# A change to a kernel

A Trainium2 kernel in raw Bass. Each change is traced through the code before it is run; then its result is given, and at the end why.

## The inputs

From the reference program:

~~~python
D_MODEL = 1024
BATCH = 1
SEQ = 256
DEPTH = 2
DEC_BATCH = 8
DEC_SEQ = 1
PAST_LEN = 1024
PAGE_SIZE = 128
BRANCH_W = D_MODEL // 2
HEAD_DIM = 64
ROPE_THETA = 500000.0
EPS = 1e-6
NEG = -1e30
FORCE = 1e9
Q_BLOCK = 128
HG_HEADS = 4
HG_K = BRANCH_W // HG_HEADS
HG_V = BRANCH_W // HG_HEADS
HG_CHUNK = 64
DSA_HEADS = BRANCH_W // HEAD_DIM
DSA_KV_HEADS = 2
IDX_HEADS = 8
IDX_DIM = 64
DSA_TOPK = 256
NSA_HEADS = BRANCH_W // HEAD_DIM
NSA_KV_HEADS = 2
CMP_BLOCK = 32
CMP_STRIDE = 16
CMP_HIDDEN = HEAD_DIM
SEL_BLOCK = 64
SEL_TOPN = 16
WINDOW = 512
DSA_KV_W = DSA_KV_HEADS * HEAD_DIM
NSA_KV_W = NSA_KV_HEADS * HEAD_DIM
IN_SPLITS = (
    HG_HEADS * HG_K, HG_HEADS * HG_K, HG_HEADS * HG_V, BRANCH_W,
    DSA_HEADS * HEAD_DIM, DSA_KV_W, DSA_KV_W, IDX_HEADS * IDX_DIM, IDX_DIM, IDX_HEADS, BRANCH_W,
    NSA_HEADS * HEAD_DIM, NSA_KV_W, NSA_KV_W, NSA_KV_W, NSA_KV_W, NSA_KV_W, NSA_KV_W, NSA_HEADS * 3, BRANCH_W,
    D_MODEL, D_MODEL, D_MODEL,
)
def setup_inputs(seed: int = 0) -> dict:
    key = jax.random.key(seed)
    ks = jax.random.split(key, 20)
    nrm = lambda k, shape, scale: scale * jax.random.normal(k, shape, jnp.float32)
    n_pages = PAST_LEN // PAGE_SIZE
    n_used = DEC_BATCH * n_pages
    n_phys = n_used + (n_used + 3) // 4
    page_table = jax.random.permutation(ks[2], n_phys)[:n_used].reshape(DEC_BATCH, n_pages).astype(jnp.int32)
    wc = min(WINDOW, PAST_LEN)
    return {
        'x_prompt': nrm(ks[0], (BATCH, SEQ, D_MODEL), 1.0),
        'x_sample': nrm(ks[1], (DEC_BATCH, DEC_SEQ, D_MODEL), 1.0),
        'cache_kv': nrm(ks[3], (DEPTH, n_phys, PAGE_SIZE, CACHE_W), 1.0),
        'page_table': page_table,
        'state_win': nrm(ks[4], (DEPTH, DEC_BATCH, wc, WIN_W), 1.0),
        'state_hgrn': nrm(ks[5], (DEPTH, DEC_BATCH, HG_HEADS, HG_K, HG_V), 0.3),
        'norm_g': 1.0 + nrm(ks[6], (DEPTH, D_MODEL), 0.02),
        'w_in': nrm(ks[7], (DEPTH, D_MODEL, IN_COLS), D_MODEL ** -0.5),
        'hgrn_lb_logits': nrm(ks[8], (DEPTH, HG_HEADS * HG_K), 0.5),
        'hgrn_onorm_g': 1.0 + nrm(ks[9], (DEPTH, HG_HEADS * HG_V), 0.02),
        'dsa_qk_norm_g': 1.0 + nrm(ks[10], (DEPTH, 2, HEAD_DIM), 0.02),
        'dsa_idx_k_norm_g': 1.0 + nrm(ks[11], (DEPTH, IDX_DIM), 0.02),
        'nsa_qk_norm_g': 1.0 + nrm(ks[12], (DEPTH, 4, HEAD_DIM), 0.02),
        'nsa_cmp_pe': nrm(ks[13], (DEPTH, 2, CMP_BLOCK, HEAD_DIM), 0.1),
        'nsa_cmp_w1': nrm(ks[14], (DEPTH, 2, CMP_BLOCK * HEAD_DIM, CMP_HIDDEN), (CMP_BLOCK * HEAD_DIM) ** -0.5),
        'nsa_cmp_b1': nrm(ks[15], (DEPTH, 2, CMP_HIDDEN), 0.01),
        'nsa_cmp_w2': nrm(ks[16], (DEPTH, 2, CMP_HIDDEN, HEAD_DIM), CMP_HIDDEN ** -0.5),
        'w_branch': nrm(ks[17], (DEPTH, 3, BRANCH_W, D_MODEL), BRANCH_W ** -0.5),
        'w_out': nrm(ks[18], (DEPTH, D_MODEL, D_MODEL), D_MODEL ** -0.5),
    }
def setup_inputs(seed=0):
    import zlib
    import numpy as np
    out = dict(_drawn_inputs(seed))
    spreads = {}
    factors = {'hgrn_onorm_g': 5.776,
     'dsa_qk_norm_g': 7.088,
     'dsa_idx_k_norm_g': 6.094,
     'nsa_qk_norm_g': 4.405,
     'nsa_cmp_pe': 5.228,
     'nsa_cmp_b1': 43.758}
    for name, (base, spread) in spreads.items():
        noise = np.random.default_rng([zlib.crc32(name.encode()), seed]).standard_normal(out[name].shape)
        drawn = base * np.exp(spread * noise) if base else spread * noise
        out[name] = jnp.asarray(drawn.astype(out[name].dtype))
    for name, factor in factors.items():
        out[name] = (out[name] * factor).astype(out[name].dtype)
    return out
~~~

## The kernel

This version passes the check below. Parts that the changes do not touch are left out, as marked.

~~~python
import numpy as np
import concourse.bass as bass
from concourse import mybir
from contextlib import ExitStack
F32 = mybir.dt.float32
I32 = mybir.dt.int32
ALU = mybir.AluOpType
ACT = mybir.ActivationFunctionType
AXX = mybir.AxisListType.X
D = 1024
LP = 256
NS = 8
LT = LP + NS
# ... lines 14 to 18 left out
HD = 64
NH = 8
KD = D // 128
# ... lines 22 to 116 left out
def constants():
# ... lines 118 to 131 left out
    for b in (0, HD):
# ... lines 133 to 141 left out
    q, k = p[:, None], np.arange(LP)[None, :]
# ... lines 143 to 149 left out
    c["chunk_reset"][:] = (np.arange(LP) % 64 != 0)
# ... lines 151 to 162 left out
def branch_gate_rows():
    m = np.zeros((24, 3, 4, 128), np.float32)
    for h in range(NH):
        for c in range(3):
            m[h * 3 + c, c, h % 4, (h // 4) * HD:(h // 4 + 1) * HD] = 1
    return m.reshape(24, 12 * 128)
def hybrid_step(nc, x_prompt, x_sample, cache_kv, page_table, state_win, state_hgrn, norm_g, w_in,
                hgrn_lb_logits, hgrn_onorm_g, dsa_qk_norm_g, dsa_idx_k_norm_g, nsa_qk_norm_g, nsa_cmp_pe,
                nsa_cmp_w1, nsa_cmp_b1, nsa_cmp_w2, w_branch, w_out, const, gate_rows,
                y_prompt, y_sample, p_rows, p_win, p_hgrn, s_rows, s_win, s_hgrn):
    ctx = ExitStack()
    with ctx:
        def sb(name, shape, dt=F32):
            return ctx.enter_context(nc.sbuf_tensor(name, shape, dt))
        def sem(name):
            return ctx.enter_context(nc.semaphore(name))
        ctx.enter_context(nc.allow_non_contiguous_dma(reason="gains and biases of a few hundred elements"))
        cst = sb("cst", [128, NCONST])
        xT = sb("xT", [128, KD, LT])
# ... lines 182 to 184 left out
        w2 = sb("w2", [HD, 3, 128])
# ... lines 186 to 202 left out
        gains_row, norm_row = small_row[64:71, 0:HD], small_row[32:32 + KD, :]
        pe_row = small_row[0:CB, :].rearrange("p (a d) -> p a d", a=2)
        gho = sb("gho", [128, 4])
        peT = sb("peT", [128, 2, CB])
        b1 = sb("b1", [128, 2])
# ... lines 208 to 242 left out
        ikst = at(14112, 2, NPG, 2 * HD)
# ... lines 244 to 252 left out
        E_ = at(18208, 4, LP)
        D_ = at(19232, 4, LP)
        M_ = at(20256, 2, 1024)
        cb = at(22304, 4, LP)
        kT = at(23360, 4, LT)
        fT = at(24416, 4, LT)
        AT = at(25472, 3, 4, 128)
        SX = (at(18208, 2, 512), at(19232, 2, 1024))
        PT = (at(21280, 2, 512), at(16128, 2, 1024))
        OC = at(22816, 3, 4, LP)
        SC = at(25888, 2, NH, NCP)
        XP = at(12192, 2, ST, 2 * NPB + 2)
        hB = at(12736, 2, 2 * NPB + 2)[0:HD]
        hS = at(12804, 2, 2 * NPB + 2)[0:HD]
        hidP = at(26368, 2, 2 * NPB)[0:HD]
        ckP = at(26432, 16)
        cvP = at(26448, 128)
        PTC = at(10656, NH, LP)
# ... lines 271 to 278 left out
        hbd = at(24576, 8, NCS)[0:HD]
        hsd = at(25080, 8, NCS)[0:HD]
        hid = at(25584, 2, 2, 2, NCS)[0:HD]
# ... lines 282 to 302 left out
        xr = at(24000, 2, D)
        xsr = at(26048, D)[0:NS]
# ... lines 305 to 309 left out
        ident, head_ones, ones, rot = K("ident"), K("head_ones"), K("ones"), K("rot")
        lvl = K("levels").rearrange("p (l t) -> p l t", l=8).bitcast(I32)
        causal = K("causal")
        ps = ctx.enter_context(nc.psum_tensor("ps", [128, 8, 512], F32))
        all_steps = []
        class Steps:
# ... lines 316 to 323 left out
                return r * self.n + (self.steps.index(step) + 1)
            def mark(self, step):
                assert self.steps[self.done % len(self.steps)] == step, (step, self.steps, self.done)
# ... lines 327 to 333 stand in the diff
        page_in = [[sem(f"page_in{i}{e}") for e in range(2)] for i in range(4)]
        win_in, rows_out, hg_out, hs_out, y_out, win_out = ([sem(f"win_in{i}") for i in range(2)], sem("rows_out"), sem("hg_out"), sem("hs_out"), sem("y_out"),
                                                    sem("win_out"))
# ... lines 337 to 339 left out
        nx_p = Steps("nx_p", [f"xT {k}" for k in range(KD)])
        nx_v = Steps("nx_v", [f"x {k}" for k in range(KD)])
# ... lines 342 to 366 left out
        hg_p = Steps("hg_p", ["a diag"] + [f"a {i}" for i in range(8)] + ["o", "kfT", "kd", "sfin", "qk", "od", "kv 0", "odT", "kv 1", "ss"])
# ... lines 368 to 391 left out
        dx_v = Steps("dx_v", [f"x {b}" for b in range(NS)])
        dx_p = Steps("dx_p", [f"x {b}" for b in range(NS)])
        ga_p = Steps("ga_p", [f"b {a} {d}" for a in range(3) for d in range(KD)] + [f"o {i}" for i in range(KD)])
# ... lines 395 to 400 stand in the diff
        eight = [slice(32 * h, 32 * h + NS) for h in range(4)]
        all4 = slice(0, 96 + NS)
        quarter = [slice(32 * h, 32 * h + 32) for h in range(4)]
        seq_cols = slice(LP, LT)
# ... lines 405 to 411 left out
        def slab_sources(name, l):
            v = slab_view(name)
            wl = w_in[bass.ds(l, 1), :, :].rearrange("a (k p) c -> p (a k) c", k=KD)
# ... lines 415 to 430 left out
            if name[0] == "b":
                wb = w_branch[bass.ds(l, 1), a, :, 512 * i:512 * i + 512]
# ... lines 433 to 436 left out
            wo = w_out[bass.ds(l, 1), :, 256 * i:256 * i + 256]
# ... lines 438 to 442 left out
        def key_and_selected(pg, c):
            return bass.AP(pg.tensor, pg[:, c:c + 128].offset, [pg.ap[0], [576, 2], [1, 128]], runtime_checks=pg.runtime_checks)
# ... lines 445 to 447 left out
        def page_rows(l, page):
            return cache_kv[bass.ds(l, 1), bass.ds(page, 1), :, :].rearrange("a b p c -> p (a b) c")[:, 0]
        def load_index_keys(engine, l, pair, pages):
            u = pair % 2
            engine.wait_ge(skey_p.sem, skey_p(l, f"T {pair - 2}") if pair >= 2 else skey_p.before(l, f"T {pair + 2}"))
            for i in range(NPG):
                for h in range(2):
                    if (2 * pair + h, i) in pages:
                        engine.dma_start(ikst[:, u, i, h * HD:h * HD + HD], page_rows(l, pages[2 * pair + h, i])[:, 256:320])\
# ... lines 457 to 473 left out
        def window_values(engine, l, s):
            sw = state_win[l, s].rearrange("(t p) c -> p t c", t=4)
            engine.dma_start(Vw[:, s, :, :], sw[:, :, 128:256]).then_inc(v_in[1], 16)
# ... lines 477 to 496 stand in the diff
                l1 = bass.ds(l, 1)
                def send(name):
# ... lines 499 to 518 left out
                            sp.dma_start(lbl[:, i, :], hgrn_lb_logits[i].rearrange("(h k) -> k h", h=4)).then_inc(lb_in, 16)
                        sp.dma_start(pt[:, :], page_table.rearrange("(o a) b -> o (a b)", o=1)).then_inc(pages_in, 16)
                if l == 0:
# ... lines 522 to 527 stand in the diff
                for name in BACK[3:]:
                    send(name)
                load_index_keys(sp, l, 2, pages)
# ... lines 531 to 534 left out
                for h in range(4):
                    sp.dma_start(S[:, :, h, :], state_hgrn[l1, :, h].rearrange("a s k v -> k (a s) v")).then_inc(S_in, 16)
                for name in GATES[3:] + STREAM[len(SLABS):len(SLABS) + 3]:
                    send(name)
                for kv in range(2):
                    for k in range(2):
                        sp.dma_start(w1[:, kv, :, k * HD:k * HD + HD],
                                     nsa_cmp_w1[l, kv].rearrange("(k t q) c -> k q t c", k=2, t=ST)[k]).then_inc(w1_in, 16)
# ... lines 543 to 553 left out
                for s in range(NS):
# ... lines 555 to 558 left out
                    sw = state_win[l1, bass.ds(s, 1), :, :].rearrange("a b (t p) c -> p (a b t) c", t=4)
# ... lines 560 to 577 left out
            for t in range(2):
                sp.wait_ge(y_a.sem, y_a(0, f"y {t}"))
                sp.wait_ge(y_v.sem, y_v(0, f"y {t}"))
                for i in range(2):
                    sp.dma_start(y_prompt[0, i * 128:i * 128 + 128, t * 512:t * 512 + 512], xr[:, i, t * 512:t * 512 + 512]).then_inc(y_out, 16)
            sp.wait_ge(y_v.sem, y_v(0, "ys"))
            sp.dma_start(y_sample.rearrange("s o d -> s (o d)"), xsr).then_inc(y_out, 16)
            sp.wait_ge(y_out, 80)
        @block.gpsimd
        def _(pool):
            nc.gpsimd.memset(w2[:, :, :], 0.0)
# ... lines 589 to 595 left out
            for l in range(DEPTH):
                l1 = bass.ds(l, 1)
# ... lines 598 to 604 left out
                for t in range(2):
                    pool.dma_start(one(p_rows[l1, 0, t * 128:t * 128 + 128, :]), row[:, t, :]).then_inc(rows_out, 16)
                    pool.dma_start(one(p_win[l1, 0, t * 128:t * 128 + 128, :]), wrow[:, t, :]).then_inc(rows_out, 16)
                pool.dma_start(one(s_rows[l1, :, 0, :]), row[0:NS, 2, :]).then_inc(rows_out, 16)
                pool.dma_start(one(s_win[l1, :, WIN - 1, :]), wrow[0:NS, 2, :]).then_inc(rows_out, 16)
                pool.dma_start(s_win[l1, :, 0:WIN - 1, :].rearrange("a s w c -> (a s) w c"),
                               state_win[l1, :, 1:WIN, :].rearrange("a s w c -> (a s) w c")).then_inc(win_out, 16)
                pool.wait_ge(hg_a.sem, hg_a(l, "sfin"))
                pool.dma_start(p_hgrn[l1, 0].rearrange("a h k v -> k (a h) v"), cb[:, :, 0:128]).then_inc(hg_out, 16)
                pool.wait_ge(hg_v.sem, hg_v(l, "sn 1"))
                pool.dma_start(s_hgrn[l1].rearrange("a s h k v -> k (a s) h v"), S[:, :, :, :]).then_inc(hs_out, 16)
                for u, h2 in enumerate(halves):
                    for kv, z in enumerate((Z_NCK, Z_NCV)):
                        for g, h in enumerate(halves):
                            nc.gpsimd.tensor_copy(XP[h2, kv, :, g * NPB:(g + 1) * NPB],
                                                  Z[h, z, 0:LP].rearrange("p (n t u) -> p t n u", t=ST, u=2)[:, :, :, u])
                        nc.gpsimd.tensor_copy(XP[h2, kv, :, 2 * NPB:], peT[h2, kv, :].rearrange("p (k t u) -> p t k u", t=ST, u=2)[:, :, :, u])
# ... lines 622 to 650 left out
        @block.tensor
        def _(pe):
            mm = nc.tensor.matmul
# ... lines 654 to 660 stand in the diff
                last = mm(ps[:, 6, 0:LT], ones, SQX[:, k, :], start=(k == 0), stop=(k == KD - 1))
                if k == KD - 1:
# ... lines 663 to 676 stand in the diff
                    slot, use, dmas = SLOT_AT[name]
                    v = slab_view(name)
                    pe.wait_ge(slab_in[slot], (l * SLOT_DMAS[slot] + dmas) * 16)
                    jobs = SLAB_OF[name][2]
                    for j, job in enumerate(jobs):
                        if only not in (None, j):
                            continue
# ... lines 684 to 691 left out
                        else:
# ... lines 693 to 699 left out
                            if job[1] == "hv":
# ... lines 701 to 705 left out
                                continue
# ... lines 707 to 742 left out
                for t in range(3):
                    n = 128 if t < 2 else NS
                    cols = slice(t * 128, t * 128 + n)
                    for z, r, o, b in ((Z_DK, 128, 0, 0), (Z_IK, HD, 128, 0), (Z_NCK, 128, 192, 0), (Z_NCV, 128, 320, 0),
                                       (Z_NSK, 128, 0, 1), (Z_NWK, 128, 128, 1)):
                        last = nc.tensor.transpose(ps[0:n, 2 + 2 * t + b, o:o + r], Z[0:r, z, cols], ident[0:r, 0:r])
                last.then_inc(rows_p.sem, rows_p.mark("rows"))
                pe.wait_ge(rows_a.sem, rows_a(l, "rows"))
                for t in range(2):
                    last = nc.tensor.transpose(ps[:, 2, t * NH:t * NH + NH], Z[0:NH, Z_IW, t * 128:t * 128 + 128], ident[0:NH, 0:NH])
# ... lines 753 to 755 left out
                mm(ps[0:NS, 3, 64:128], Z[0:HD, Z_IK, seq_cols], QF[0:HD, 0, :], start=True, stop=True)
# ... lines 757 to 776 left out
                for pair in range(4):
# ... lines 778 to 782 left out
                    for i in range(NPG):
                        last = nc.tensor.transpose(ps[:, 2 + 2 * u + i // 4, (i % 4) * 128:(i % 4) * 128 + 128], ikst[:, u, i, :], ident)
# ... lines 785 to 821 left out
                for i in range(8):
# ... lines 823 to 825 left out
                    if i < 7:
                        if i:
                            pe.wait_ge(hg_v.sem, hg_v(l, f"a {i - 2}" if i >= 2 else "a diag"))
# ... lines 829 to 835 stand in the diff
                    last.then_inc(hg_p.sem, hg_p.mark(f"a {i}"))
                    project(*next(gates))
                project(*next(gates))
# ... lines 839 to 842 left out
                for h in range(4):
                    c = slice(h * 128, h * 128 + 128)
                    mm(ps[:, 6, c], HV[:, 0, c], AT[:, 0, h, :], start=True, stop=True)
                    mm(ps[:, 7, c], HV[:, 0, c], AT[:, 2, h, :], start=True, stop=False)
                    last = mm(ps[:, 7, c], HV[:, 1, c], AT[:, 1, h, :], start=False, stop=True)
# ... lines 848 to 851 left out
                for t in range(2):
                    for h in range(4):
                        last = nc.tensor.transpose(ps[:, 2 + t, h * 128:h * 128 + 128], kf[:, h, t * 128:t * 128 + 128], ident)
                last.then_inc(hg_p.sem, hg_p.mark("kfT"))
                for h in range(4):
                    last = mm(ps[eight[h], 5, 0:128], kT[:, h, seq_cols], ident, start=True, stop=True)
# ... lines 858 to 879 left out
                def outer(i):
                    for h in range(4):
                        last = mm(ps[:, (2, 3, 6, 7)[h], :], HK[eight[h], :], VD[eight[h], 4 * i:4 * i + 4, :], start=True, stop=True)
                    last.then_inc(hg_p.sem, hg_p.mark(f"kv {i}"))
# ... lines 884 to 886 left out
                nc.tensor.transpose(ps[:, 4, all4], od[all4], ident[all4, all4]).then_inc(hg_p.sem, hg_p.mark("odT"))
# ... lines 888 to 912 left out
                for a in range(3):
                    for t in range(2):
                        for g in range(2):
# ... lines 916 to 919 left out
                            for kb in range(t + 1):
                                for j in range(4):
                                    last = nc.tensor.transpose(ps[:, (g, 2 + 2 * g + kb)[t], j * 128:j * 128 + 128], x[:, j, kb * 128:kb * 128 + 128], ident)
# ... lines 923 to 940 left out
                pe.wait_ge(w1_in, l * 64 + 64)
                for kv in range(2):
                    for t in range(ST):
                        last = mm(ps[:, kv, 0:2 * NPB + 2], w1[:, kv, t, :], XP[:, kv, t, :], start=(t == 0), stop=(t == ST - 1))
# ... lines 945 to 950 stand in the diff
                last.then_inc(cp_p.sem, cp_p.mark("out 0"))
                pe.wait_ge(cp_a.sem, cp_a(l, "hid 1"))
                for g in range(2):
                    last = mm(ps[0:NCP, 5, g * HD:(g + 1) * HD], hidP[:, 1, g * NPB:g * NPB + NCP], w2[:, 2, 0:HD], start=True, stop=True)
# ... lines 955 to 967 left out
                for t in range(2):
                    for h in range(NH):
                        last = nc.tensor.transpose(ps[0:NCP, h // 2, (h % 2) * 256 + t * 128:(h % 2) * 256 + t * 128 + 128], SC[:, t, h, :], ident)
# ... lines 971 to 1004 left out
                def compress(g, part):
                    kv = part // 2
                    for t in range(4 * (part % 2), 4 * (part % 2) + 4):
                        last = mm(ps[:, 7, kv * 256:(kv + 1) * 256], w1[:, kv, t, :], cT[:, g % 2, kv, t, :], start=(t == 0), stop=(t == ST - 1))
                    if part == 3:
                        last.then_inc(dc_p.sem, dc_p.mark(f"h {g}"))
                def compressed(g):
                    pe.wait_ge(dc_a.sem, dc_a(l, f"hid {g}"))
                    for x in range(2):
                        mm(ps[:, 7, 0:2 * NCS], w2[:, x, :], hid[:, 0, x].rearrange("p b n -> p (b n)"), start=(x == 0), stop=(x == 1))
                    for b in range(2):
                        for x in range(2):
                            o = 128 + 128 * b + HD * x
                            last = mm(ps[0:NCS, 7, o:o + HD], hid[:, 1, x, b, :], w2[:, 2, 0:HD], start=True, stop=True)
                    last.then_inc(dc_p.sem, dc_p.mark(f"w {g}"))
                for w in range(NW):
# ... lines 1021 to 1025 left out
                    if j < 4:
# ... lines 1027 to 1030 left out
                        for bank, cols in ((kb, (0, 384)), (kb + 1, (128, 256))):
                            for a, c in enumerate(cols):
                                for i in range(2):
                                    o = a * 256 + i * 128
                                    last = nc.tensor.transpose(ps[:, bank, o:o + 128], kst[:, u % 4, i, c:c + 128], ident)
                    else:
                        pe.wait_ge(win_in[s % 2], (l * 4 + s // 2 + 1) * 16)
                        for t in range(4):
                            last = nc.tensor.transpose(ps[:, kb, t * 128:t * 128 + 128], kws[:, s % 2, t, :], ident)
# ... lines 1040 to 1071 left out
                nc.tensor.transpose(ps[0:NCS, 4, 0:ROWS], sc4[0:ROWS, 0:NCS], ident[0:ROWS, 0:ROWS]).then_inc(dc_p.sem, dc_p.mark("t cmp"))
# ... lines 1073 to 1084 left out
                for i in range(8):
                    nc.tensor.transpose(ps[:, 2 + 4 * (i // 4), (i % 4) * 128:(i % 4) * 128 + 128], SS[:, i * 128:i * 128 + 128], ident)
                for i in range(4):
                    nc.tensor.transpose(ps[:, 4, i * ROWS:(i + 1) * ROWS], SW[0:ROWS, i * 128:i * 128 + 128], ident[0:ROWS, 0:ROWS])
                nc.tensor.transpose(ps[0:NS, 4, 256:384], dr[:, 24:24 + NS], ident)
                nc.tensor.transpose(ps[0:NS, 4, 384:448], dr[0:ROWS, 32:32 + NS], ident[0:ROWS, 0:ROWS]).then_inc(dc_p.sem, dc_p.mark("PT"))
# ... lines 1091 to 1108 left out
                nc.tensor.transpose(ps[:, 6, 0:128], so[:, 0, :], ident)
                for a in range(2):
                    last = nc.tensor.transpose(ps[:, 6, 128 + a * ROWS:128 + (a + 1) * ROWS], so[0:ROWS, 1 + a, :], ident[0:ROWS, 0:ROWS])
# ... lines 1112 to 1129 left out
                def rows_again(k):
                    pe.wait_ge(nx_v.sem, nx_v(l + 1, f"x {k}"))
                    c = slice((k % 4) * 128, (k % 4) * 128 + 128)
                    for t in range(2):
                        last = nc.tensor.transpose(ps[:, 4 + 2 * t + k // 4, c], xT[:, k, t * 128:t * 128 + 128], ident)
                    last.then_inc(y_p.sem, y_p.mark(f"y {k}"))
                for d in range(KD):
                    v = arrived(f"o{d // 2}")
                    if d >= 4:
                        pe.wait_ge(nx_v.sem, nx_v(l + 1, f"x {d - 4}"))
# ... lines 1140 to 1146 left out
                    if not ends and d >= 2:
                        sum_squares(l + 1, d - 2)
# ... lines 1149 to 1159 left out
        def _(act):
# ... lines 1161 to 1167 left out
            for l in range(DEPTH):
                for k in range(KD):
                    act.wait_ge(nx_v.sem, nx_v(l, f"x {k}"))
                    A(SQX[:, k, :], xT[:, k, :], ACT.Square).then_inc(norm_a.sem, norm_a.mark(f"sq {k}"))
# ... lines 1172 to 1262 left out
                A(D_, fT[:, :, 0:LP], ACT.Ln).then_inc(hg_a.sem, hg_a.mark("ln"))
# ... lines 1264 to 1280 left out
                copy(AT[:, 2, :, :], ps[:, 6, :].rearrange("p (h t) -> p h t", h=4)).then_inc(hg_a.sem, hg_a.mark("far"))
# ... lines 1282 to 1336 left out
                for kv in range(2):
                    act.wait_ge(cp_p.sem, cp_p(l, f"h {kv}"))
                    copy(hB[:, kv, :], ps[HD:128, kv, 0:2 * NPB + 2]).then_inc(cp_a.sem, cp_a.mark(f"hb {kv}"))
                silu_gates(slice(2, 3))
                for kv in range(2):
                    act.wait_ge(cp_v.sem, cp_v(l, f"sum {kv}"))
                    A(hidP[:, kv, :], hS[:, kv, 0:2 * NPB], ACT.Silu, bias=hbias[0:HD, kv:kv + 1]).then_inc(cp_a.sem, cp_a.mark(f"hid {kv}"))
                take(2)
                for kv in range(2):
                    act.wait_ge(cp_p.sem, cp_p(l, f"out {kv}"))
                    if kv == 0:
# ... lines 1348 to 1350 left out
                    last.then_inc(cp_a.sem, cp_a.mark(f"out {kv}"))
# ... lines 1352 to 1362 left out
                def shift(g):
                    act.wait_ge(dc_p.sem, dc_p(l, f"h {g}"))
                    copy(hbd, ps[HD:128, 7, :].rearrange("p (x n) -> p x n", x=8)[:, :, 1:]).then_inc(dc_a.sem, dc_a.mark(f"hb {g}"))
                def hidden(g):
                    act.wait_ge(dc_v.sem, dc_v(l, f"sum {g}"))
                    for kv in range(2):
                        last = A(hid[:, kv].rearrange("p g b n -> p (g b) n"), hsd[:, 4 * kv:4 * kv + 4, :], ACT.Silu, bias=hbias[0:HD, kv:kv + 1])
# ... lines 1370 to 1431 left out
            for t in range(2):
                act.wait_ge(y_p.sem, y_p(0, f"y {4 * t + 3}"))
                copy(xr[:, 0, t * 512:t * 512 + 512], ps[:, 4 + t, :]).then_inc(y_a.sem, y_a.mark(f"y {t}"))
        @block.vector
        def _(ve):
            TT, TS, STT, TC = nc.vector.tensor_tensor, nc.vector.tensor_scalar, nc.vector.scalar_tensor_tensor, nc.vector.tensor_copy
# ... lines 1438 to 1445 left out
            ve.memset(tkv[:, :], 0.0)
            for q, h in enumerate(quarter):
                ve.memset(sgn[h, :], -1.0 if q in (1, 2) else 1.0)
# ... lines 1449 to 1455 stand in the diff
                for h in halves:
                    TC(gains[h, :], ps[0:HD, 7, 64:71])
                    for a, r in enumerate(halves):
                        TC(peT[h, a, :], ps[r, 7, 0:CB])
                ve.drain().then_inc(norm_v.sem, norm_v.mark("small"))
            def lower_bounds():
# ... lines 1462 to 1465 left out
                TT(lbl[:, 0:DEPTH, :], lbl[:, 0:DEPTH, :], st[:, 0:4].unsqueeze(1).to_broadcast([128, DEPTH, 4]), ALU.subtract).then_inc(lb_v, 1)
# ... lines 1467 to 1471 left out
                TT(lbl[:, 0:DEPTH, :], lbl[:, 0:DEPTH, :], st[:, 4:8].unsqueeze(1).to_broadcast([128, DEPTH, 4]), ALU.mult)
                ve.drain().then_inc(x_ready, 1)
            small(0)
            for l in range(DEPTH):
                ve.wait_ge(norm_a.sem, norm_a(l, "rstd"))
                for k in range(KD):
                    STT(hT[:, k, :], xT[:, k, :], gx[:, k:k + 1], rstd, ALU.mult, ALU.mult).then_inc(norm_v.sem, norm_v.mark(f"hT {k}"))
# ... lines 1479 to 1498 left out
                for g, h in enumerate(halves):
                    hh = slice(4 * g, 4 * g + 4)
                    TC(qf[0:HD, 0, :, hh], Z[h, Z_IQ:Z_IQ + 4, seq_cols].rearrange("p j s -> p s j"))
                    TC(qf[h, 1, :, hh], Z[h, Z_DQ:Z_DQ + 4, seq_cols].rearrange("p j s -> p s j"))
                    TC(qf[h, 2, :, hh], Z[h, Z_NQ:Z_NQ + 4, seq_cols].rearrange("p j s -> p s j"))
                for i, z in enumerate((Z_DK, Z_NSK, Z_NWK)):
                    TC(kn[:, i, :], Z[:, z, seq_cols])
                    TC(vn[:, i, :], values(i, 2)[0:NS])
                ve.drain()
                for a in range(2):
                    TC(QC[:, a, :].rearrange("p (b x) -> p b x", b=NS)[:, :, 0:NH], qf[:, 1 + a, :, :])
                ve.drain().then_inc(sidx_v.sem, sidx_v.mark("qf"))
                i8 = ident[0:NS, 0:NH]
                TT(iwD, Z[0:NH, Z_IW, seq_cols].unsqueeze(2).to_broadcast([NH, NS, NH]), i8.unsqueeze(1).to_broadcast([NH, NS, NH]), ALU.mult)\
# ... lines 1513 to 1516 left out
                for u, h2 in enumerate(halves):
                    for g, h in enumerate(halves):
                        TC(qi[h2, :, u * NH + 4 * g:u * NH + 4 * g + 4], Z[h, Z_IQ:Z_IQ + 4, LP + u:LT:2].rearrange("p j a -> p a j"))
# ... lines 1520 to 1549 left out
                ve.memset(AT[:, 0:2, :, :], 0.0)
# ... lines 1551 to 1556 left out
                q, k = Z[:, Z_HQ:Z_HQ + 4, 0:LP], kT[:, :, 0:LP]
                tot = cb.rearrange("p h (c t) -> p h c t", c=4)[:, :, :, 63]
                def decays(i):
                    d = DE[i % 2]
                    if i <= 6:
# ... lines 1562 to 1564 left out
                        mid = b[:, :, 0, w - 1:w].to_broadcast([128, 1024 // (2 * w), w])
# ... lines 1566 to 1568 left out
                        else:
                            TC(o[:, :, 1, :], b[:, :, 1, :])
                    else:
                        b = cb.rearrange("p h (c t) -> p h c t", c=4)
                        o = d.rearrange("p h (c t) -> p h c t", c=4)
                        T = lambda c: tot[:, :, c:c + 1].to_broadcast([128, 4, 64])
                        m = 4 if i == 8 else 2
                        TT(o[:, :, 0:m, :], tot[:, :, 0:m].unsqueeze(3).to_broadcast([128, 4, m, 64]), b[:, :, 0:m, :], ALU.subtract)
                        if i == 7:
                            TC(o[:, :, 2, :], b[:, :, 2, :])
# ... lines 1579 to 1581 left out
                        else:
# ... lines 1583 to 1586 left out
                            TT(o[:, :, 1, :], o[:, :, 1, :], st[:, 0:4].unsqueeze(2).to_broadcast([128, 4, 64]), ALU.add)
                            ve.drain()
                            TT(o[:, :, 0, :], o[:, :, 0, :], st[:, 4:8].unsqueeze(2).to_broadcast([128, 4, 64]), ALU.add)
                    ve.drain().then_inc(hg_v.sem, hg_v.mark(f"d {i}"))
                def merge(i, banks, level):
# ... lines 1592 to 1599 stand in the diff
                        x = unsorted if n else scores_in
                        nc.vector.max(sorted_[all4, 8 * n:8 * n + 8], x[all4])
                        ve.drain()
# ... lines 1603 to 1605 left out
                def best_of_pairs():
                    for a in (0, 2):
                        TC(pairs_[eight[a]], sorted_[eight[a + 1]])
# ... lines 1609 to 1621 left out
                def threshold():
                    one = eight[0]
                    TC(pairs_[one], sorted_[eight[2]])
# ... lines 1625 to 1631 left out
                    for q in range(1, 4):
                        TC(tkv[eight[q], 0:1], tkv[one, 0:1])
# ... lines 1634 to 1641 left out
                def limits():
                    one, counts = eight[0], tkv[0:NS, 4:12].rearrange("p (k q) -> p q k", q=4)
                    for q in range(4):
                        TC(counts[:, q, :], tkv[eight[q], 2:4])
# ... lines 1646 to 1653 left out
                    for q in range(1, 4):
                        TC(tkv[eight[q], 1:2], tkv[one, 3 + q:4 + q])
                    ve.drain()
                def dropped_ties():
                    nc.vector.tensor_tensor_scan(rank[all4], ones[all4, 0:1].to_broadcast([96 + NS, NQ + 1]), equal[all4], 0.0, ALU.mult, ALU.add)
# ... lines 1659 to 1690 left out
                TT(VD[all4], HVs[all4].unsqueeze(1).to_broadcast([96 + NS, NS, 128]),
                   K("own_32")[all4].unsqueeze(2).to_broadcast([96 + NS, NS, 128]), ALU.mult).then_inc(hg_v.sem, hg_v.mark("vd"))
# ... lines 1693 to 1697 left out
                for i in range(2):
                    ve.wait_ge(hg_p.sem, hg_p(l, f"kv {i}"))
                    for h in range(4):
                        for s in range(4):
                            x = S[:, 4 * i + s, h, :]
                            c = LP + 4 * i + s
                            STT(x, x, fT[:, h, c:c + 1], ps[:, (2, 3, 6, 7)[h], s * 128:s * 128 + 128], ALU.mult, ALU.add)
                    ve.drain().then_inc(hg_v.sem, hg_v.mark(f"sn {i}"))
                def masked(a, t):
                    ve.wait_ge(at_p.sem, at_p(l, f"s {a}{t}"))
                    m = msk if a == 0 else causal
                    for g in range(2):
                        x = SX[t][:, g, :].rearrange("p (j s) -> p j s", j=4)
                        c = 8 * t + 4 * g
                        if t == 0:
                            STT(x, ps[:, g, :].rearrange("p (j s) -> p j s", j=4), SCALE, m[:, 0:128].unsqueeze(1).to_broadcast([128, 4, 128]), ALU.mult, ALU.add)
                        else:
                            STT(x, ps[:, 2 + 2 * g:4 + 2 * g, :].rearrange("p c (j s) -> p (c j) s", j=2), SCALE, m[:, 128:384].unsqueeze(1).to_broadcast([128, 4, 256]), ALU.mult, ALU.add)
# ... lines 1716 to 1718 left out
                def out_of_psum(a, t):
                    ve.wait_ge(at_p.sem, at_p(l, f"o {a}{t}"))
                    o, c = ps[:, 6 + t, :].rearrange("p (j t) -> p j t", j=4), slice(t * 128, t * 128 + 128)
                    last = TT(Y[:, 1, :, c], o, Y[:, 1, :, c], ALU.mult) if a == 0 else TC(OC[:, a, :, c], o)
                    last.then_inc(at_v.sem, at_v.mark(f"ev {a}{t}"))
                def normalised(a):
                    for t, g in GH:
# ... lines 1726 to 1728 left out
                        nc.vector.reciprocal(st[:, 16 + c:20 + c], sa[:, c:c + 4])
                        ve.drain()
                        TT(x, x, st[:, 16 + c:20 + c].unsqueeze(2).to_broadcast([128, 4, n]), ALU.mult)
# ... lines 1732 to 1737 stand in the diff
                ve.drain()
                TT(Y[:, 0], Y[:, 0], HO, ALU.mult)
                ve.drain().then_inc(at_v.sem, at_v.mark("y0"))
# ... lines 1741 to 1749 left out
                for kv in range(2):
                    ve.wait_ge(cp_a.sem, cp_a(l, f"hb {kv}"))
                    TT(hS[:, kv, 0:2 * NPB + 1], ps[0:HD, kv, 0:2 * NPB + 1], hB[:, kv, 1:2 * NPB + 2], ALU.add)
                    ve.drain()
                    TT(hbias[0:HD, kv:kv + 1], hS[:, kv, 2 * NPB:2 * NPB + 1], b1[0:HD, kv:kv + 1], ALU.add)\
                        .then_inc(cp_v.sem, cp_v.mark(f"sum {kv}"))
                left_out(range(23, 32))
                ve.wait_ge(cp_p.sem, cp_p(l, "s"))
                for t in range(2):
                    for g in range(2):
                        STT(SC[:, t, 4 * g:4 * g + 4], ps[:, 4 + 2 * g + t, 0:4 * NCP].rearrange("p (h c) -> p h c", h=4), SCALE,
                            K("cmp_add")[:, t * NCP:(t + 1) * NCP].unsqueeze(1).to_broadcast([128, 4, NCP]), ALU.mult, ALU.add)
# ... lines 1762 to 1765 left out
                TT(scb, scb, st[:, 0:16].unsqueeze(2).to_broadcast([128, 16, NCP]), ALU.subtract).then_inc(cp_v.sem, cp_v.mark("s"))
# ... lines 1767 to 1771 left out
                TT(scb, scb, st[:, 32:48].unsqueeze(2).to_broadcast([128, 16, NCP]), ALU.mult)
                ve.drain()
                TT(SC, SC, K("cmp_mul").rearrange("p (t c) -> p t c", t=2).unsqueeze(2).to_broadcast([128, 2, NH, NCP]), ALU.mult)\
# ... lines 1775 to 1783 left out
                for g, r in enumerate(halves):
                    for t in range(2):
                        TC(OC[r, 0, :, t * 128:t * 128 + 128], ps[r, 4 + 2 * g + t, :].rearrange("p (j t) -> p j t", j=4))
                ve.drain().then_inc(cp_v.sem, cp_v.mark("ev"))
                for i in range(12):
                    c, j = i // 4, i % 4
                    ve.wait_ge(cp_p.sem, cp_p(l, f"gb {i}"))
                    if c == 0:
                        TT(OC[:, 0, j, :], ps[:, i % 4, 0:LP], OC[:, 0, j, :], ALU.mult)
                    else:
                        TT(OC[:, c, j, :], ps[:, i % 4, 0:LP], OC[:, c, j, :], ALU.mult)
                        ve.drain()
                        TT(OC[:, 0, j, :], OC[:, 0, j, :], OC[:, c, j, :], ALU.add)
                    TC(gbs[:, i, :], ps[:, i % 4, seq_cols])
                    ve.drain().then_inc(cp_v.sem, cp_v.mark(f"gb {i}"))
                TT(Y[:, 2, :, 0:LP], Y[:, 2, :, 0:LP], OC[:, 0], ALU.mult)
                ve.drain().then_inc(cp_v.sem, cp_v.mark("prompt done"))
                def join(g):
                    ve.wait_ge(dc_a.sem, dc_a(l, f"hb {g}"))
                    TT(hsd, ps[0:HD, 7, :].rearrange("p (x n) -> p x n", x=8)[:, :, 0:NCS], hbd, ALU.add).then_inc(dc_v.sem, dc_v.mark(f"sum {g}"))
                for w in range(NW):
                    s, j = w // NU, w % NU
                    if j < 4:
# ... lines 1807 to 1809 left out
                        for u in range(2):
                            last = TC(blocks_of(s, j, u)[:, :, 0], pairs_of(4 + 2 * (w % 2), 0, u))
# ... lines 1812 to 1854 left out
                TC(PTcx.rearrange("p (b x) -> p b x", b=NS)[:, :, 0:NH], PTc[0:NCS].rearrange("p (b h) -> p b h", b=NS))\
# ... lines 1856 to 1859 left out
                TC(d17, ps[lo, 3, 0:NSEL]).then_inc(dc_v.sem, dc_v.mark("imp"))
# ... lines 1861 to 1874 left out
                STT(x, dr[lo, 0:NSEL - 1].unsqueeze(2).to_broadcast([ROWS, NSEL - 1, SB]), NEG, x, ALU.mult, ALU.add)
# ... lines 1876 to 1886 left out
                for b in range(NS):
# ... lines 1888 to 1891 left out
                    TC(own_cols(PTx[b % 2], b), own_cols(PTd, b))
# ... lines 1893 to 1896 left out
                TC(so[0:ROWS, 2, :], ps[0:ROWS, 7, 0:128])
# ... lines 1898 to 1925 left out
                for d in range(KD):
                    ve.wait_ge(ga_p.sem, ga_p(l, f"o {d}"))
                    TT(xT[:, d, :], xT[:, d, :], ps[:, d % 4, 0:LT], ALU.add).then_inc(nx_v.sem, nx_v.mark(f"x {d}"))
                    if d == 2 and l + 1 < DEPTH:
                        small(l + 1)
                if l == DEPTH - 1:
                    for t in range(2):
                        ve.wait_ge(y_p.sem, y_p(0, f"y {4 * t + 3}"))
                        TC(xr[:, 1, t * 512:t * 512 + 512], ps[:, 6 + t, :]).then_inc(y_v.sem, y_v.mark(f"y {t}"))
                    ve.wait_ge(y_p.sem, y_p(0, "ys"))
                    TC(xsr.rearrange("p (b c) -> p b c", b=2), ps[0:NS, 0:2, :]).then_inc(y_v.sem, y_v.mark("ys"))
# ... lines 1937 to 1965 left out
~~~

## The check

Each version is built for the chip and then run in the instruction-level simulator with its race detector on. The run must end, and the outputs must be finite and agree with the reference within bounds. A version can fail by a data race, a semaphore race, a deadlock, NaN or inf, wrong values, a read of memory that it has not written, or a refusal by the build. The simulator fills memory that was never written with NaN and refuses most reads of bytes that still belong to an earlier tile.

## Change 1, to the kernel above

~~~diff
--- before.py
+++ after.py
@@ -327,7 +327,7 @@
                 self.done += 1
                 return 1
         consts_in, x_in, pages_in, small_in = sem("consts_in"), sem("x_in"), sem("pages_in"), sem("small_in")
-        w1_in = sem("w1_in")
+        w1_in, late_in = sem("w1_in"), sem("late_in")
         S_in, gsel_in, v_in = sem("S_in"), sem("gsel_in"), [sem(f"v_in{i}") for i in range(2)]
         slab_in = [sem(f"slab_in{i}") for i in range(NSLOT)]
         ik_in = [[sem(f"ik_in{u}{i}") for i in range(2)] for u in range(2)]
@@ -395,6 +395,9 @@
         ga_a = Steps("ga_a", [f"sg {a}" for a in range(3)])
         ga_v = Steps("ga_v", [f"b {a} {d}" for a in range(3) for d in range(KD)])
         block = ctx.enter_context(nc.Block())
+        XB = (0, 1, 2, 3, 4, 5, 7, 0)
+        def later(x, i):
+            return x.rearrange("p (n z w) -> p n z w", z=2, w=1 << i)[:, :, 1, :]
         cosb = lambda n: K("cos").unsqueeze(1).to_broadcast([128, n, LT])
         sinb = lambda n: K("sin").unsqueeze(1).to_broadcast([128, n, LT])
         halves = (slice(0, HD), slice(HD, 128))
@@ -477,20 +480,22 @@
         @block.sync
         def _(sp):
             sp.dma_start(cst[:, 0:NFIRST], const[:, 0:NFIRST]).then_inc(first_in, 16)
+            sp.dma_start(xsr, x_sample.rearrange("s o d -> s (o d)")).then_inc(x_in, 16)
             for t in range(2):
                 sp.dma_start(xr[:, t, :], x_prompt[0, t * 128:t * 128 + 128]).then_inc(x_in, 16)
-            sp.dma_start(xsr, x_sample.rearrange("s o d -> s (o d)")).then_inc(x_in, 16)
             def small_loads(l):
                 l1 = bass.ds(l, 1)
                 sp.dma_start(norm_row, norm_g[l1, :].rearrange("a (k p) -> (a k) p", k=KD)).then_inc(small_in, 16)
-                sp.dma_start(gho[:, :], hgrn_onorm_g[l1, :].rearrange("a (h v) -> v (a h)", h=4)).then_inc(small_in, 16)
                 sp.dma_start(gains_row[0:2, :], dsa_qk_norm_g[l1].rearrange("a g d -> (a g) d")).then_inc(small_in, 16)
                 sp.dma_start(gains_row[2:3, :], dsa_idx_k_norm_g[l1]).then_inc(small_in, 16)
                 sp.dma_start(gains_row[3:7, :], nsa_qk_norm_g[l1].rearrange("a g d -> (a g) d")).then_inc(small_in, 16)
                 sp.dma_start(pe_row, nsa_cmp_pe[l1].rearrange("a k s d -> s (a k) d")).then_inc(small_in, 16)
-                sp.dma_start(b1[0:HD, :], nsa_cmp_b1[l1].rearrange("a k d -> d (a k)")).then_inc(small_in, 16)
+            def late_loads(l):
+                l1 = bass.ds(l, 1)
+                sp.dma_start(gho[:, :], hgrn_onorm_g[l1, :].rearrange("a (h v) -> v (a h)", h=4)).then_inc(late_in, 16)
+                sp.dma_start(b1[0:HD, :], nsa_cmp_b1[l1].rearrange("a k d -> d (a k)")).then_inc(late_in, 16)
                 for i, (kv, c) in enumerate(((0, 0), (0, HD), (1, 0))):
-                    sp.dma_start(w2[:, i, c:c + HD], nsa_cmp_w2[l, kv]).then_inc(small_in, 16)
+                    sp.dma_start(w2[:, i, c:c + HD], nsa_cmp_w2[l, kv]).then_inc(late_in, 16)
             sp.wait_ge(init_done, 2)
             small_loads(0)
             for l in range(DEPTH):
@@ -522,6 +527,7 @@
                     sp.wait_ge(pages_in, 16)
                     pages = page_numbers(sp, 0)
                 load_index_keys(sp, l, 0, pages)
+                late_loads(l)
                 for name in BACK[:3]:
                     send(name)
                 load_index_keys(sp, l, 1, pages)
@@ -654,7 +660,7 @@
             pe.wait_ge(first_in, 16)
             pe.wait_ge(init_done, 2)
             def small_transposes(l):
-                pe.wait_ge(small_in, l * 160 + 160)
+                pe.wait_ge(small_in, l * 80 + 80)
                 nc.tensor.transpose(ps[:, 7, 0:71], small_row[0:71, :], ident[0:71, 0:71]).then_inc(norm_p.sem, norm_p.mark("small"))
             def sum_squares(l, k):
                 pe.wait_ge(norm_a.sem, norm_a(l, f"sq {k}"))
@@ -663,14 +669,18 @@
                     last.then_inc(norm_p.sem, norm_p.mark("sum"))
             pe.wait_ge(x_in, 48)
             for k in range(KD):
+                if k == KD - 1:
+                    pe.wait_ge(nx_v.sem, nx_v(0, "x 0"))
                 c = slice(k * 128, k * 128 + 128)
                 for t in range(2):
-                    nc.tensor.transpose(ps[:, k, t * 128:t * 128 + 128], xr[:, t, c], ident)
-                nc.tensor.transpose(ps[:, k, LP:LT], xsr[:, c], ident[0:NS, 0:NS]).then_inc(nx_p.sem, nx_p.mark(f"xT {k}"))
-            pe.wait_ge(nx_v.sem, nx_v(0, f"x {KD - 1}"))
+                    nc.tensor.transpose(ps[:, XB[k], t * 128:t * 128 + 128], xr[:, t, c], ident)
+                nc.tensor.transpose(ps[:, XB[k], LP:LT], xsr[:, c], ident[0:NS, 0:NS]).then_inc(nx_p.sem, nx_p.mark(f"xT {k}"))
+                if k >= 3:
+                    sum_squares(0, k - 3)
+            sum_squares(0, KD - 3)
+            sum_squares(0, KD - 2)
             small_transposes(0)
-            for k in range(KD):
-                sum_squares(0, k)
+            sum_squares(0, KD - 1)
             pe.sem_inc(skey_p.sem, skey_p.n)
             for l in range(DEPTH):
                 def project(name, only=None):
@@ -829,7 +839,7 @@
                         for t in range(2):
                             for h in range(4):
                                 x = m[:, h, t * 128:t * 128 + 128]
-                                last = mm(ps[:, b + t, h * 128:h * 128 + 128], x, x, start=True, stop=True)
+                                last = mm(ps[:, b + t, h * 64:h * 64 + 64].rearrange("p (n w) -> p n w", w=1 << i), x, later(x, i), start=True, stop=True)
                     else:
                         for h in range(4):
                             last = mm(ps[:, 6, h * 128:h * 128 + 128], m[:, h, 0:128], m[:, h, 128:256], start=True, stop=True)
@@ -945,6 +955,7 @@
                     last.then_inc(cp_p.sem, cp_p.mark(f"h {kv}"))
                 mix(2)
                 pe.wait_ge(at_v.sem, at_v(l, "ev 21"))
+                pe.wait_ge(late_in, l * 80 + 80)
                 pe.wait_ge(cp_a.sem, cp_a(l, "hid 0"))
                 for g in range(2):
                     last = mm(ps[:, 4, 0:NCP], w2[:, g, :], hidP[:, 0, g * NPB:g * NPB + NCP], start=(g == 0), stop=(g == 1))
@@ -1449,7 +1460,7 @@
             ve.drain().then_inc(init_done, 1)
             for k in range(KD):
                 ve.wait_ge(nx_p.sem, nx_p(0, f"xT {k}"))
-                TC(xT[:, k, :], ps[:, k, 0:LT]).then_inc(nx_v.sem, nx_v.mark(f"x {k}"))
+                TC(xT[:, k, :], ps[:, XB[k], 0:LT]).then_inc(nx_v.sem, nx_v.mark(f"x {k}"))
             def small(l):
                 ve.wait_ge(norm_p.sem, norm_p(l, "small"))
                 TC(gx[:, :], ps[:, 7, 32:32 + KD])
@@ -1592,8 +1603,14 @@
                     ve.wait_ge(hg_p.sem, hg_p(l, "a diag" if i < 0 else f"a {i}"))
                     rest()
                     for t in range(2):
-                        nc.vector.copy_predicated(AT[:, t, :, :], lvl[:, level:level + 1, :].to_broadcast([128, 4, 128]),
-                                                  ps[:, banks + t, :].rearrange("p (h t) -> p h t", h=4))
+                        if i < 0:
+                            nc.vector.copy_predicated(AT[:, t, :, :], lvl[:, level:level + 1, :].to_broadcast([128, 4, 128]),
+                                                      ps[:, banks + t, :].rearrange("p (h t) -> p h t", h=4))
+                            continue
+                        w = 1 << level
+                        nc.vector.copy_predicated(AT[:, t, :, :].rearrange("p h (n z w) -> p h n z w", z=2, w=w)[:, :, :, 1, :],
+                                                  later(lvl[:, level, :], level).unsqueeze(1).to_broadcast([128, 4, 64 // w, w]),
+                                                  ps[:, banks + t, 0:256].rearrange("p (h n w) -> p h n w", h=4, w=w))
                     ve.drain().then_inc(hg_v.sem, hg_v.mark("a diag" if i < 0 else f"a {i}"))
                 def left_out(rounds):
                     for n in rounds:
@@ -1732,6 +1749,7 @@
                         ve.drain().then_inc(at_v.sem, at_v.mark(f"n {a}{t}{g}"))
                 masked(0, 0)
                 ve.wait_ge(hg_a.sem, hg_a(l, "rs"))
+                ve.wait_ge(late_in, l * 80 + 80)
                 rs = HSQ.rearrange("p (h t) -> p h t", h=4)
                 for h in range(4):
                     STT(HO[:, h, :], HO[:, h, :], gho[:, h:h + 1], rs[:, h, :], ALU.mult, ALU.mult)
~~~

### Trace

1. The hunks, in order.
   - Hunk 1: a new semaphore `late_in`.
   - Hunk 2: `XB = (0,1,2,3,4,5,7,0)` as a PSUM bank map, and `later(x, i)`, which takes the odd halves of blocks of 2·2^i columns.
   - Hunk 3: the `xsr` DMA moves before the `xr` DMAs. `small_loads` keeps the norm, three gains and pe DMAs. `late_loads` takes `gho`, `b1` and three `w2` DMAs.
   - Hunk 4: SP calls `late_loads(l)` after the first index keys.
   - Hunk 5: PE waits on `small_in` at `l * 80 + 80`.
   - Hunk 6: the opening transposes use `XB`. `sum_squares` interleaves with them, the `x 7` wait goes, and `small_transposes(0)` moves.
   - Hunk 7: the level matmuls write 64 columns per head.
   - Hunks 8 and 11: PE and DVE wait on `late_in` at `l * 80 + 80`.
   - Hunk 9: the DVE copy reads bank `XB[k]`.
   - Hunk 10: `merge` copies only the later columns.

2. Semaphore counts. `small_loads` issues norm, gains 0:2, gains 2:3, gains 3:7 and pe: five DMAs, 80. Layer 0 waits for 80 and layer 1 for 160. `late_loads` issues `gho`, `b1` and three `w2`: five, 80, with the same thresholds. The old ten gave 160. `x_in` still receives three increments, and PE waits for the total of 48, so the issue order does not matter. The counts match.

3. Does every reader of the late data have a wait?
   - `gho` is read by `STT(HO..., gho[:, h:h + 1], ...)`. DVE waits on `late_in` three lines above, before the loop over h.
   - `b1` is read by `TT(hbias..., b1[0:HD, kv:kv + 1], ALU.add)`, which is later in the DVE program than that wait.
   - `w2` is read by the `out 0` matmuls, directly after PE's new wait, and by `out 1` and `compressed(g)` later in PE's program. No printed PE matmul reads `w2` earlier.
   - The zeroing of `w2` on the Pool comes before SP's `init_done` wait, as the old loads required.
   - `small_transposes` reads `small_row` and `ident`, and `small` takes gains, pe and gx from PSUM bank 7. Neither needs a moved tensor.

4. Can `late_loads(1)` overwrite `gho`, `b1` or `w2` while layer 0 still reads them? The old `small_loads(1)` wrote the same tensors, and its call is in a left-out line. It must be in SP's layer-0 pass, because DVE runs `small(l + 1)` at d == 2 of layer 0's output. `late_loads(1)` is in SP's next pass, behind every wait that protected the old writes. A wait holds the issuing sequencer before a DMA goes out, so the new writes only move later. Layer 0's 80 on `late_in` was consumed by PE before `compressed`, so the two layers' increments do not mix. The ordering is inherited from the earlier waits.

5. Can the later issue deadlock? Before `late_loads(l)` SP passes only work that it already passed before `BACK[:3]`. `load_index_keys(sp, l, 0, pages)` waits on `skey_p.before`, which for layer 0 is met by PE's `sem_inc`. The consumers, `rs` on DVE and `out 0` on PE, come after projections that need slabs sent behind this point. `late_loads` adds no wait to SP. No cycle is visible.

6. The opening on PE, by hand. k=0,1,2: transposes to banks 0, 1, 2. k=3: bank 3, then `sum_squares(0, 0)` into bank 6, waiting on `sq 0`, which waits on `x 0`, which waits on `xT 0`: already issued. k=4, 5: banks 4 and 5, with sums 1 and 2. k=6: bank 7, with sum 3. k=7: wait `x 0`, bank 0, sum 4. Afterwards come sums 5 and 6, `small`, and sum 7. All eight sums run in order, start at k=0 and stop at k=7. Bank 6 holds no transpose now, so the open accumulation there is not cleared: the Trainium skill's PSUM page limits the clearing to the output's own bank and quadrants.

7. Bank reuse.
   - Bank 0 at k=7: DVE's `x 0` copy is complete through the wait before the transposes.
   - Bank 7: `small_transposes(0)` overwrites the k=6 data. It follows `sum_squares(0, 6)`, whose `sq 6` wait rests on ACT having waited for `x 6`. The bank 7 copy has finished.
   - The removed wait on `x 7` also covered the reuse of banks 0 and 1 by later projections. `sum_squares(0, 7)` waits for `sq 7`, which waits for `x 7`, so the guard survives.
   - DVE's `TC` reads `XB[k]` and matches the PE writer for each k. DVE reading bank 7 for k=6 meets no PE write, since k=7 goes to bank 0.

   These close without a collision.

8. Step marks. `norm_p` receives `small` and then `sum`, the old order, because only k == 7 marks `sum`. `nx_p` marks run `xT 0` to `xT 7` in order. DVE reaches `small(0)` only after copying `x 7`, and PE reaches `small` without needing DVE beyond `x 6`. That holds.

9. The level matmuls. For i=0, w=1: `later(x, 0)` is [128, 64, 1], columns 1, 3, ..., 127; the output is 64 columns viewed as [128, 64, 1]. For i=3, w=8: [128, 8, 8] on both sides. For i=6, w=64: [128, 1, 64], columns 64 to 127. The four heads fill columns 0 to 255 of the bank. Each is a single `start=True, stop=True` matmul, so clearing bits between heads loses nothing. The stationary operand stays the full 128 columns, so all 128 key rows are written. A strided SBUF moving operand in later dims within a partition is legal.

10. Is dropping the early columns correct? `mm(ps[:, 6, c], HV[:, 0, c], AT[:, 0, h, :])` contracts over AT's partitions, so partitions are keys and columns are queries. `decays` splits each 2w block into an earlier part against `mid` and a later part. A level-i pair then has its query in the later half and its key in the earlier half. The mask is needed only in z=1 columns, and the skipped columns keep the memset zero or other levels' values.

11. `copy_predicated` shapes. AT's view is [128, 4, 64/w, w] with steps 128, 2w and 1. The mask is [128, 64/w, w] broadcast over 4. The PSUM data is `0:256` as [128, 4, 64/w, w]. Head h, block n, offset r reads column h·64 + n·w + r, exactly where step 9 put it. Three free dims already occur on VectorE (`TT(SC, SC, ...)`). There is one PSUM input, the mask is SBUF int32, and all operands start at partition 0. No unwritten column above 255 is read.

12. Does `level` equal the PE's `i`? The `merge` calls and the levels table are left out. Eight levels with seven pair levels and a diagonal fit level = i with the diagonal at 7. A different numbering would break shapes or values. The printed lines do not contradict level = i, and `i < 0` keeps the full form for the diagonal with its unchanged matmul.

13. Weighing. No printed line gives a race, a cycle or a wrong column. The riskiest new access is the reuse of bank 7 by `small_transposes(0)`, closed by `sum_squares(0, KD - 2)` ahead of it. The remaining doubt is the unseen level numbering and any unseen reader of the late tensors. The forecast is a pass.

Verdict before the run: it passes the check (chance of passing: 88 in 100).

### Result

The version passed the check. It also gave the right result on a Trainium2 chip.

## Why change 1 passed

A near version read memory that it had not written, or went out of bounds:

~~~text
RuntimeError: Attempt to read data for psum tensor ps (id: 1) accessed memory that's partially uninitialized
~~~

From that version to this one:

~~~diff
--- before.py
+++ after.py
@@ -396,5 +396,5 @@
         ga_v = Steps("ga_v", [f"b {a} {d}" for a in range(3) for d in range(KD)])
         block = ctx.enter_context(nc.Block())
-        XB = [k % 5 for k in range(KD)]
+        XB = (0, 1, 2, 3, 4, 5, 7, 0)
         def later(x, i):
             return x.rearrange("p (n z w) -> p n z w", z=2, w=1 << i)[:, :, 1, :]
@@ -670,6 +670,6 @@
             pe.wait_ge(x_in, 48)
             for k in range(KD):
-                if k >= 5:
-                    pe.wait_ge(nx_v.sem, nx_v(0, f"x {k - 5}"))
+                if k == KD - 1:
+                    pe.wait_ge(nx_v.sem, nx_v(0, "x 0"))
                 c = slice(k * 128, k * 128 + 128)
                 for t in range(2):
~~~

The change could most easily have broken at PSUM bytes that the old opening filled as a side effect. Before it, `ps[:, k, ...]` wrote columns 0 to 263 of all eight banks on 128 partitions.

With `XB = (0, 1, 2, 3, 4, 5, 7, 0)` the transposes still cover banks 0 to 5 and 7. The eight `sum_squares` matmuls write `ps[:, 6, 0:LT]`, so all eight banks keep that coverage.

The near version's `k % 5` reaches banks 0 to 4 only. Bank 5 then gets nothing in the opening, and bank 7 only the 71 columns of `small_transposes`. Its run stopped on a read of `ps` that was "partially uninitialized".

The message names no reader. A likely one is a read of bank 7 after `mm(ps[eight[q], 7, 0:NQ], ...)`, which fills 8 partitions in each group of 32. A read over `all4` would also take the rows between; that read is in left-out lines.

The changed wait is not the cause: in the near version `x {k - 5}` covers each bank that `k % 5` reuses. In this version `x 0` covers the only bank that the loop's transposes reuse, and `sum_squares(0, KD - 2)` holds bank 7 until its copy is done. The deciding rule, that PSUM must be written before it is read, comes from the check and the message.

The trace in hindsight. The forecast was right, but its closing reason was not the one that the near run exposes. Steps 6 and 7 recounted the banks and showed that reuse is ordered. Neither asked whether later partial-row reads still find every bank written; step 11 asked about unwritten columns only for the merge operands.



Step 4 rested on the left-out call of `small_loads(1)`, and step 12 on the left-out `merge` calls and levels table. The pass settles, for these runs, the doubts over level numbering and unseen readers of `gho`, `b1` and `w2`. The chip's right result supports the same on hardware.

To carry over. When a change remaps opening writes over PSUM banks, check besides bank reuse which columns and partitions each bank loses, since a later read wider than its own writer may depend on those earlier writes.
